# A change to a kernel

A Trainium2 kernel in Tile. Each change is traced through the code before it is run; then its result is given, and at the end why.

## The inputs

From the reference program:

~~~python
D_MODEL = 1024
BATCH = 1
SEQ = 256
DEPTH = 1
CHUNK = 64
Q_BLOCK = 128
ATT_WIDTH = D_MODEL // 2
ATT_HEAD_DIM = 64
ATT_HEADS = ATT_WIDTH // (2 * ATT_HEAD_DIM)
LRU_WIDTH = D_MODEL - ATT_WIDTH
LRU_BLOCKS = 8
LRU_BLOCK_DIM = LRU_WIDTH // LRU_BLOCKS
LRU_C = 8.0
CONV_WIDTH = 4
IN_COLS = 3 * ATT_WIDTH + 2 * LRU_WIDTH
N_EXPERTS = 32
TOP_K = 4
D_EXPERT = D_MODEL
SWIGLU_LIMIT = 7.0
SWIGLU_ALPHA = 1.702
EXPERT_BLOCK = 256
ALPHA = (2.0 * DEPTH) ** 0.25
BETA = (8.0 * DEPTH) ** -0.25
LN_EPS = 1e-5
SUBLN_EPS = 1e-5
kernel_name = "hybrid_diffattn_rglru_moe_deepnorm"
~~~

The reference program's inputs, by name, type and shape:

~~~text
x: float32 [1, 256, 1024]
ln0_g: float32 [1024]
ln0_b: float32 [1024]
w_in: float32 [1, 1024, 2560]
conv_w: float32 [1, 4, 512]
conv_b: float32 [1, 512]
w_rg_a: float32 [1, 8, 64, 64]
b_rg_a: float32 [1, 8, 64]
w_rg_x: float32 [1, 8, 64, 64]
b_rg_x: float32 [1, 8, 64]
lru_lambda: float32 [1, 512]
lam_q1: float32 [1, 64]
lam_k1: float32 [1, 64]
lam_q2: float32 [1, 64]
lam_k2: float32 [1, 64]
subln_g: float32 [1, 128]
w_out: float32 [1, 1024, 1024]
ln1_g: float32 [1, 1024]
ln1_b: float32 [1, 1024]
w_router: float32 [1, 1024, 32]
b_router: float32 [1, 32]
w_gu: float32 [1, 32, 1024, 2048]
b_gu: float32 [1, 32, 2048]
w_down: float32 [1, 32, 1024, 1024]
b_down: float32 [1, 32, 1024]
ln2_g: float32 [1, 1024]
ln2_b: float32 [1, 1024]
~~~

## The kernel

This version passes the check below. Parts that the changes do not touch are left out, as marked.

~~~python
import math
from contextlib import ExitStack
import concourse.bass as bass
import concourse.tile as tile
from concourse import mybir
from concourse._compat import with_exitstack
from concourse.masks import make_identity
F32 = mybir.dt.float32
F32R = mybir.dt.float32r
I32 = mybir.dt.int32
AF = mybir.ActivationFunctionType
OP = mybir.AluOpType
AX = mybir.AxisListType
ENG = mybir.EngineType
P = 128
D = 1024
T = 256
NT = T // P
KT = D // P
H = 4
NE = 32
CAP = 64
OCAP = 32
ALPHA = 2.0 ** 0.25
EPS = 1e-5
LAM_INIT = 0.8 - 0.6 * math.exp(-0.0)
BIG = 1e30
BIGGEST = 3.4028234663852886e38
NW1 = 12
NW2 = 7
NW3 = 2
LATE = 13
NPRE = 7
SLOTS = (0, 0, 0, 0, 0, 0, 0, 3, 0, 1, 2, 4, 0, 0, 6, 0, 0, 7, 5, 8, 9)
NH = 12
NOF = (T - CAP) // OCAP
WARM = (9, 0, 2, 2)
SB = 4
LOP = ((0, 2, 3), (1, 3), (1, 3), (0, 1, 3), (0, 1, 2, 3), (0, 2), (1,))
RING = 1024
TKW = dict(schedule_with_timeline_sim=True)
GROUPS = [[e, e + 1] for e in range(0, NE, 2)]
@with_exitstack
def trunk(ctx, tc, x, ln0_g, ln0_b, w_in, conv_w, conv_b, w_rg_a, b_rg_a, w_rg_x, b_rg_x,
          lru_lambda, lam_q1, lam_k1, lam_q2, lam_k2, subln_g, w_out, ln1_g, ln1_b,
          w_router, b_router, w_gu, b_gu, w_down, b_down, ln2_g, ln2_b, out):
    nc = tc.nc
    ctx.enter_context(tc.manual_schedule(engines={ENG.PE, ENG.SP}))
    V, A, PE, G, SP = nc.vector, nc.scalar, nc.tensor, nc.gpsimd, nc.sync
    PSUM = bass.MemoryType.PSUM
    keep = ctx.enter_context(tc.tile_pool(name="keep", bufs=1))
    wpool = ctx.enter_context(tc.tile_pool(name="wpool", bufs=NW1, reuse_waits="tile"))
    sb, sa, sr = ExitStack(), ExitStack(), ExitStack()
    pb = sb.enter_context(tc.tile_pool(name="pb", bufs=1, side="right"))
    pr = sr.enter_context(tc.tile_pool(name="pr", bufs=1, side="right"))
    pa = sa.enter_context(tc.tile_pool(name="pa", bufs=1))
    s1p, s2p = ExitStack(), ExitStack()
    psp = s1p.enter_context(tc.tile_pool(name="psp", bufs=4, space=PSUM, side="right"))
    pss = s2p.enter_context(tc.tile_pool(name="pss", bufs=2, space=PSUM))
    wpool2 = []
    def f32(ap):
        return ap.bitcast(F32)
    def ps1(name):
        return psp.tile([P, 512], F32, tag="ps", name=name)
    def ps2(name):
        return pss.tile([P, 2, 512], F32, tag="sc", name=name)
    acc = [keep.tile([P, D], F32, name=f"acc{t}") for t in range(NT)]
    def kunit(t, name, shape=(P, D)):
        return keep.tile(list(shape), F32, tag=f"K{t}", name=name)
    def unit(tag, name, shape=(P, 4, T), dtype=F32):
        return pa.tile(list(shape), dtype, tag=tag, name=name)
    def wtile(name, pool=0):
        return (wpool, *wpool2)[pool].tile([P, 2048], F32, tag=f"w{pool}", name=name)
    def load_in(c, parts=1):
        src = w_in[0][:, c * 512:(c + 1) * 512].rearrange("(j p) n -> p j n", p=P)
        ws = []
        for h in range(2):
            w = wtile(f"win{c}_{h}").rearrange("p (j n) -> p j n", j=4)
            n = 4 // parts
            for i in range(0, 4, n):
                SP.dma_start(w[:, i:i + n], src[:, 4 * h + i:4 * h + i + n])
            ws.append(w)
        return ws
    def load_out(c):
        ws = []
        for h in range(2):
            w = wtile(f"wout{c}_{h}").rearrange("p (j n) -> p j n", j=2)
            o = c * 512 + h * 256
            SP.dma_start(w, w_out[0][o:o + 256, :].rearrange("(j p) n -> p j n", p=P))
            ws.append(w)
        return ws
    def in_pair(c, jp):
        return win[c][jp // 2][:, 2 * (jp % 2):2 * (jp % 2) + 2]
    tmps = [pa.tile([P, 2, T], F32, tag="s", bufs=SB, name=f"xn{k2}") for k2 in range(SB)]
# ... lines 95 to 101 left out
    distm = pa.tile([P, 384], F32, name="distm")
    lamt = pa.tile([1, 6, 64], F32, name="lamt")
    lamr, lam2 = lamt[:, 0:4], lamt[:, 4:6]
    rows_d = pa.tile([16, P], F32, tag="rows", name="rows_d")
    rows_c = pa.tile([32, P], F32, tag="rows", name="rows_c")
    rows_1 = keep.tile([16, P], F32, name="rows_1")
    row_s = pa.tile([1, P], F32, name="row_s")
    xf = x.rearrange("b (t p) d -> p (b t) d", p=P)
    xt = [kunit(t, f"x{t}") for t in range(NT)]
    for t in range(NT):
        for n in range(2):
            SP.dma_start(xt[t][:, n * 512:(n + 1) * 512], xf[:, t, n * 512:(n + 1) * 512])
    for i, r in enumerate((ln0_g, ln0_b)):
        SP.dma_start(rows_d[8 * i:8 * i + 8, :], r.rearrange("(k c) -> k c", c=P))
    win, wout = {}, {}
    win[0] = load_in(0, 2)
    win[1] = load_in(1)
    for i, l in enumerate((lam_q1, lam_k1, lam_q2, lam_k2)):
        SP.dma_start(lamr[:, i, :], l)
    win[3] = load_in(3)
    SP.dma_start(rows_c[0:16, :], conv_w[0].rearrange("w (b c) -> (w b) c", c=P))
    SP.dma_start(rows_c[16:20, :], conv_b.rearrange("o (b c) -> (o b) c", c=P))
    SP.dma_start(rows_c[20:24, :], b_rg_a[0].rearrange("(b two) d -> b (two d)", two=2))
    SP.dma_start(rows_c[24:28, :], b_rg_x[0].rearrange("(b two) d -> b (two d)", two=2))
    SP.dma_start(rows_c[28:32, :], lru_lambda.rearrange("o (b c) -> (o b) c", c=P))
    G.memset(wg, 0.0)
    for i, w in enumerate((w_rg_a, w_rg_x)):
        s = w[0].rearrange("(b two) c d -> two c b d", two=2)
        for g in range(2):
            SP.dma_start(wg[g * 64:(g + 1) * 64, i, :, g * 64:(g + 1) * 64], s[g])
    for i, r in enumerate((ln1_g, ln1_b)):
        SP.dma_start(rows_1[8 * i:8 * i + 8, :], r[0].rearrange("(k c) -> k c", c=P))
    SP.dma_start(row_s, subln_g)
    win[2] = load_in(2)
    win[4] = load_in(4)
    wout[0] = load_out(0)
    wr = pb.tile([P, KT, NE], F32, name="wr")
    SP.dma_start(wr, w_router[0].rearrange("(j p) e -> p j e", p=P))
    br = pb.tile([1, NE], F32, name="br")
    SP.dma_start(br, b_router)
    bgu = pa.tile([P, 512], F32, tag="atto", name="bgu")
    bgs = [keep.tile([P, 512], F32R, name=f"bgu{i}") for i in range(2)]
    for q in range(4):
        SP.dma_start(bgu[q * 32:(q + 1) * 32, :], b_gu[0][:, q * 512:(q + 1) * 512])
    wout[1] = load_out(1)
    nchunk = [0]
    W = {}
    seq = [(e, h) for e in range(NE - 2) for h in range(NH)]
    seq += [(NE - 2 + i // KT, i % KT) for i in range(2 * KT)]
    seq += [(e, h) for e in (NE - 2, NE - 1) for h in range(KT, NH)]
    seq.insert(LATE * NH + KT, (LATE, NH))
    def load_chunk():
        i = nchunk[0]
        nchunk[0] += 1
        if i >= len(seq):
            return
        e, h = seq[i]
        w = wtile(f"we{e}_{h}", SLOTS[i % len(SLOTS)])
        if h < KT:
            SP.dma_start(w, w_gu[0, e][h * P:(h + 1) * P, :])
        elif h == NH:
            SP.dma_start(w[:NE, :D], b_down[0])
        else:
            w = w.rearrange("p (g n) -> p g n", g=2)
            s = w_down[0, e].rearrange("(g k p) n -> p g k n", g=2, p=P)[:, :, h - KT]
            for g in (slice(0, 1), slice(1, 2)) if i >= len(seq) - 2 else (slice(0, 2),):
                SP.dma_start(w[:, g], s[:, g])
        W[e, h] = w
    def w_dn(e, k, c0, n):
        return W[e, KT + k % 4][:, k // 4, c0:c0 + n]
    for _ in range(NPRE):
        load_chunk()
    ident = keep.tile([P, P], F32, name="ident")
    make_identity(nc, ident)
    warm = keep.tile([P, 1], F32, name="warm")
    eps_t = keep.tile([P, 1], F32, name="eps_t")
    V.memset(eps_t, EPS)
    zero_t = keep.tile([P, 1], F32, name="zero_t")
    V.memset(zero_t, 0.0)
    A.activation(warm, eps_t, AF.Sqrt)
    ones = keep.tile([P, P], F32, name="ones")
    G.memset(ones, 1.0)
    G.iota(distm[:, 0:128], pattern=[[-1, 128]], base=0, channel_multiplier=1,
           allow_small_or_imprecise_dtypes=True)
    G.iota(distm[:, 128:384], pattern=[[-1, 256]], base=128, channel_multiplier=1,
           allow_small_or_imprecise_dtypes=True)
    before = pb.tile([P, P], F32, name="before")
    G.memset(before, 1.0)
    G.affine_select(out=before, in_=before, pattern=[[1, P]], compare_op=OP.is_gt, fill=0.0,
                    base=0, channel_multiplier=-1)
    iota2 = keep.tile([P, 2, CAP], F32, name="iota2")
    G.iota(iota2, pattern=[[0, 2], [1, CAP]], base=1, channel_multiplier=0,
           allow_small_or_imprecise_dtypes=True)
    sq = {}
    def ln_var(st, name, pool):
        mv = pool.tile([P, 2], F32, tag="mv", bufs=2, name=f"mv_{name}")
        V.bn_aggr(mv, st)
        rs = pool.tile([P, 1], F32, tag="rs", bufs=2, name=f"rs_{name}")
        sq[name] = A.activation(rs, mv[:, 1:2], AF.Sqrt, bias=eps_t, scale=1.0)
        return mv, rs
    def ln_finish(st, name, pool):
        mv, rs = ln_var(st, name, pool)
        V.reciprocal(rs, rs)
        return mv, rs
    def split(hi, src, lo, eng=None, act=True):
        if act:
            A.activation(hi, src, AF.Copy)
        else:
            V.tensor_copy(hi, src)
        return (eng or V).tensor_sub(lo, src, f32(hi))
    def bcast_row(ps, rows, j, start=True, stop=True):
        PE.matmul(ps, ident[:16, j:j + 1].to_broadcast([16, P]), rows, start=start, stop=stop, skip_group_check=True)
    def small_transpose(dst, src, ps, rows):
        PE.matmul(ps[:, :rows], src, ident[:rows, :rows], start=True, stop=True)
        V.tensor_copy(dst, ps[:, :rows])
    def pieces(name):
        return [pr.tile([P, 1024], F32R, tag=tag, bufs=n, name=f"{tag}{name}") for tag, n in (("hi", 4), ("lo", 3))]
    halves = {}
    def f32hi(c, jp):
        halves[c, jp] = [t.rearrange("p (j n) -> p j n", j=2) for t in pieces(f"{c}_{jp}")]
        return halves[c, jp][0]
    def split_lo(c, jp):
        hi, lo = halves[c, jp]
        (G if jp in LOP[c] else V).tensor_sub(lo, in_pair(c, jp), f32(hi))
    def split_in(c):
        last = None
        for jp in range(4):
            hi, lo = [t.rearrange("p (j n) -> p j n", j=2) for t in pieces(f"{c}_{jp}")]
            i = split(hi, in_pair(c, jp), lo, G if jp in LOP[c] else V)
            halves[c, jp] = hi, lo
            if jp not in LOP[c]:
                last = i
        return last
    def split_out(c):
        for j in range(4):
            if (c, j) == (1, 3):
                hi = pr.tile([P, 1024], F32R, tag="hi", bufs=4, name="hio1_3")
                lo = keep.tile([P, D], F32R, tag="K1", name="loo1_3")
            else:
                hi, lo = pieces(f"o{c}_{j}")
            split(hi, wout[c][j // 2][:, j % 2], lo, G if j in LOP[5 + c] else V)
            halves[5 + c, j] = hi, lo
    lps = [ps2(f"lnb{i}") for i in range(2)]
    wps = [lps[1][:, i] for i in range(2)]
    def busy(n, ps=None):
        for i in range(n):
            PE.matmul(wps[0][:, :P] if ps is None else ps, ident, ident, start=True, stop=True)
    busy(WARM[0])
    gb = pa.tile([P, 2, KT], F32, name="gb")
    hold = pr.tile([P, 1024], F32R, tag="hi", bufs=4, name="hold")
    V.memset(f32(hold[:, 0:1]), 0.0)
    xh = pr.tile([P, KT, T], F32R, tag="xh", name="xh")
    pst = [psp.tile([P, 2, T], F32, tag="ps", name=f"xT{k2}") for k2 in range(4)]
    st0 = [pa.tile([P, 2, 6], F32, tag="st", bufs=2, name=f"st0_{t}") for t in range(NT)]
    def stats(t, h):
        V.bn_stats(st0[t][:, h], xt[t][:, h * 512:(h + 1) * 512])
    def rows_n(t, mv, rs):
        V.tensor_scalar(xt[t], xt[t], mv[:, 0:1], rs, op0=OP.subtract, op1=OP.mult)
        for k in range(KT):
            PE.transpose(pst[k // 2][:, k % 2, t * P:(t + 1) * P], xt[t][:, k * P:(k + 1) * P], ident)
    def lnb_rows(i, ks):
        for k in ks:
            bcast_row(lps[i][:, k // 4, k % 4 * P:(k % 4 + 1) * P], rows_d, i * KT + k, k % 4 == 0)
# ... lines 265 to 277 left out
    def rest(k2):
        sl = slice(2 * k2, 2 * k2 + 2)
        return V.tensor_sub(xo[:, sl], tmps[k2], f32(xh[:, sl]))
# ... lines 281 to 313 left out
    def passes(c, jp, j, k, m):
        hi, lo = halves[c, jp]
        ms = slice(m * P, (m + 1) * P)
        return (hi[:, j, ms], xh[:, k]), (hi[:, j, ms], xo[:, k]), (lo[:, j, ms], xh[:, k])
    def proj(c, ps, ks, ms=(0, 1, 2, 3)):
        for k in ks:
            for m in ms:
                for i, (a, b) in enumerate(passes(c, k // 2, k % 2, k, m)):
                    PE.matmul(ps[m // 2][:, m % 2], a, b, start=k == 0 and m % 2 == 0 and i == 0,
                              stop=k == KT - 1 and i == 2, skip_group_check=True)
    def pj(c):
        return [psp.tile([P, 2, T], F32, tag="ps", name=f"pj{c}_{h}") for h in range(2)]
# ... lines 326 to 328 left out
    ps = pj(0)
# ... lines 330 to 333 left out
    ps = pj(1)
# ... lines 335 to 343 left out
    lams = pa.tile([1, 2], F32, name="lams")
    lam1 = pa.tile([1, 1], F32, name="lam1")
    lam = pa.tile([P, 1], F32, name="lam")
    with tc.issue_after(ln_xo.ins):
        V.tensor_mul(lam2, lamr[:, 0::2, :], lamr[:, 1::2, :])
    V.tensor_reduce(lams, lam2, axis=AX.X, op=OP.add)
    A.activation(lams, lams, AF.Exp)
    V.tensor_sub(lam1, lams[:, 0:1], lams[:, 1:2])
    V.tensor_scalar(lam1, lam1, LAM_INIT, None, op0=OP.add)
    ps = ps2("ps_lam")[:, 0]
# ... lines 354 to 360 left out
    def scores(h):
# ... lines 362 to 367 left out
        s = pa.tile([P, 2, 384], F32, tag="s", bufs=SB, name=f"s{h}")
# ... lines 369 to 371 left out
        mx = pa.tile([P, 2, 2], F32, tag="mx", bufs=2, name=f"mx{h}")
        zs = pa.tile([P, 2, 2], F32, tag="zs", bufs=2, name=f"zs{h}")
# ... lines 374 to 392 left out
    pc = pa.tile([P, 8, 4], F32, name="pc")
# ... lines 394 to 406 left out
    csp = pa.tile([P, 4], F32, name="csp")
    e1 = pa.tile([P, 4], F32, name="e1")
    s1 = pa.tile([P, 4], F32, name="s1")
    z1 = pa.tile([P, 4], F32, name="z1")
    h1 = pa.tile([P, 4], F32, name="h1")
    ncsp = pa.tile([P, 4], F32, name="ncsp")
# ... lines 413 to 430 left out
    def values(ks):
        for k in ks:
            hi, lo = halves[2, k // 2]
            for t in range(NT):
                ts = slice(t * P, (t + 1) * P)
                for i, (a, b) in enumerate(((xh[:, k, ts], hi[:, k % 2]), (xo[:, k, ts], hi[:, k % 2]),
                                            (xh[:, k, ts], lo[:, k % 2]))):
                    PE.matmul(vps[t], a, b, start=k == 0 and i == 0, stop=k == KT - 1 and i == 2)
    def weights_t(h):
        ps = ps1(f"aT{h}")
        for i in range(3):
            PE.transpose(ps[:, i * P:(i + 1) * P], sm[h][:, 0, i * P:(i + 1) * P], ident)
        A.activation(sm[h][:, 1], ps[:, :384], AF.Copy)
# ... lines 444 to 452 left out
    for which, dst, bi in ((0, r_t, 5), (1, i_t, 6)):
        for h in range(2):
            ps = psp.tile([P, 2, T], F32, tag="ps", name=f"gate{which}_{h}")
# ... lines 456 to 474 left out
    V.scalar_tensor_tensor(th, a2, 1.0, th, op0=OP.add, op1=OP.mult)
# ... lines 476 to 478 left out
    gsub = pa.tile([P, 1], F32, name="gsub")
    gb1 = keep.tile([P, 2, KT], F32, name="gb1")
    ps = ps1("gb1_ps")
# ... lines 482 to 484 left out
    on = unit("U2", "on", (P, NT, H, P))
    ms = pa.tile([P, NT, H], F32, name="ms")
# ... lines 487 to 504 left out
    wrg = pb.tile([P, KT, NE], F32, name="wrg")
    wrb = pb.tile([P, KT, NE], F32, name="wrb")
    wsum = pb.tile([P, 2, NE], F32, name="wsum")
    cwb = pb.tile([P, 2, NE], F32, name="cwb")
# ... lines 509 to 512 left out
    atth = pa.tile([P, 4, T], F32R, tag="atth", name="atth")
    atto = pa.tile([P, 4, T], F32R, tag="atto", name="atto")
    for hh in range(2):
        atp = ps2(f"atp{hh}")[:, 0].rearrange("p (h t) -> p h t", h=2)
        for h in range(2):
            for qt in range(NT):
                PE.transpose(atp[:, h, qt * P:(qt + 1) * P], on[:, qt, 2 * hh + h], ident)
        hs = slice(2 * hh, 2 * hh + 2)
        A.activation(atth[:, hs], atp, AF.Identity, bias=zero_t, scale=gsub)
        att_lo = V.scalar_tensor_tensor(atto[:, hs], atp, gsub, f32(atth[:, hs]), op0=OP.mult, op1=OP.subtract)
# ... lines 523 to 533 left out
    with tc.issue_after(msq.ins):
        for h in range(2):
            hs = slice(2 * h, 2 * h + 2)
            A.activation(gl[:, hs], gps[h], AF.Gelu_apprx_tanh)
            V.tensor_mul(rec[:, hs], rec[:, hs], gl[:, hs])
            split(rech[:, hs], rec[:, hs], reco[:, hs])
    split_out(1)
    ps = ps2("cw_ps")[:, 0]
    PE.matmul(ps[:, :2 * NE], ones, wsum, start=True, stop=False, skip_group_check=True)
    PE.matmul(ps[:, NE:2 * NE], ones[0:1, :], br, start=False, stop=True, skip_group_check=True)
    V.tensor_copy(cwb, ps[:, :2 * NE].rearrange("p (a b) -> p a b", a=2))
    mix = [[ps1(f"mix{t}_{n}") for n in range(2)] for t in range(NT)]
    def out_mm(t, n, h, o, hl, first, last):
        ts, ns = slice(t * P, (t + 1) * P), slice(n * 512, (n + 1) * 512)
        for i, (a, b) in enumerate(((h[:, ts], hl[0][:, ns]), (o[:, ts], hl[0][:, ns]), (h[:, ts], hl[1][:, ns]))):
            PE.matmul(mix[t][n], a, b, start=first and i == 0, stop=last and i == 2)
    for j in range(4):
        for t in range(NT):
            for n in range(2):
                out_mm(t, n, atth[:, j], atto[:, j], halves[5, j], j == 0, False)
    def out_rec(t, n, js=range(4)):
        for j in js:
            out_mm(t, n, rech[:, j], reco[:, j], halves[6, j], False, j == 3)
    pgu, begun = [], {}
    def open_pgu():
        pgu.append(ctx.enter_context(tc.tile_pool(name="pgu", bufs=3, space=PSUM, reuse_waits="tile")))
    def begin_gu(e, w=CAP, bs=None):
        n = 2 * D * w // P
        ps = begun.pop(e, {}) if w == CAP else {}
        for b in range(n // 512) if bs is None else bs:
            if b in ps:
                continue
            ps[b] = pgu[0].tile([P, 512], F32, tag="gu", name=f"h{e}_{b}") if w == CAP else mc(f"h{e}")
            ng = P // w
            pick = keep.tile([P, ng, w], F32R, tag="pick", bufs=2, name=f"pick{e}_{b}")
            A.activation(pick, ident.rearrange("p (g c) -> p g c", g=ng)[:, :, 32 * b + e:32 * b + e + 1]
                         .to_broadcast([P, ng, w]), AF.Copy)
            for i in range(2):
                PE.matmul(ps[b], pick.rearrange("p g w -> p (g w)"), bgs[i], start=i == 0, stop=False,
                          skip_group_check=True)
        if w == CAP:
            begun[e] = ps
        return ps
    n1 = [kunit(t, f"n1_{t}") for t in range(NT)]
    rT = pr.tile([P, KT, T], F32, tag="xh", name="rT")
    sel = keep.tile([P, NT, NE], F32, name="sel")
    gate = keep.tile([P, NT, NE], F32, name="gate")
    posm = keep.tile([P, NT, NE], F32, name="posm")
    st1 = [pb.tile([P, 2, 6], F32, tag="st", bufs=2, name=f"st1_{t}") for t in range(NT)]
    def residual(t, n):
        ns = slice(n * 512, (n + 1) * 512)
        V.scalar_tensor_tensor(acc[t][:, ns], acc[t][:, ns], ALPHA, mix[t][n], op0=OP.mult, op1=OP.add)
        V.bn_stats(st1[t][:, n], acc[t][:, ns])
    def rows_t(t, n):
        ps = ps2(f"rT{t}_{n}")[:, 0] if t == 0 else ps1(f"rT{t}_{n}")
        for j in range(4):
            k = n * 4 + j
            PE.transpose(ps[:, j * P:(j + 1) * P], acc[t][:, k * P:(k + 1) * P], ident)
        return A.activation(rT[:, n * 4:n * 4 + 4, t * P:(t + 1) * P], ps.rearrange("p (j n) -> p j n", j=4), AF.Copy)
    def logits(t, ps, ks=range(KT)):
        for k in ks:
            PE.matmul(ps, rT[:, k, t * P:(t + 1) * P], wrg[:, k], start=k == 0, stop=k == KT - 1)
    def small(tag, t, n):
        return pb.tile([P, n], F32, tag=tag, bufs=2, name=f"{tag}{t}")
    L, rem = [], []
    def top4(t, ps, mv, rs):
        nm, lb = small("nm", t, 1), small("lb", t, NE)
        m, z = small("m8", t, 8), small("z", t, NE + 4)
        l, r = keep.tile([P, NE + 4], F32, name=f"L{t}"), keep.tile([P, 2], F32, name=f"rem{t}")
        L.append(l), rem.append(r)
        V.memset(l[:, NE:], -BIGGEST)
        V.tensor_scalar(nm, mv[:, 0:1], rs, -1.0, op0=OP.mult, op1=OP.mult)
# ... lines 606 to 609 left out
        V.max(m, l[:, :NE])
        V.tensor_scalar(r[:, 0:1], m[:, 0:1], -1.0, None, op0=OP.mult)
        V.memset(m[:, 4:8], -BIGGEST)
        V.match_replace(z, m, l, -BIGGEST)
        return V.tensor_tensor(sel[:, t], z[:, :NE], l[:, :NE], op=OP.not_equal)
    def normal(t, mv, rs, nm=None):
        if nm is None:
            V.tensor_scalar(n1[t], acc[t], mv[:, 0:1], rs, op0=OP.subtract, op1=OP.mult)
        else:
            A.activation(n1[t], acc[t], AF.Identity, bias=nm, scale=rs)
        G.memset(acc[t], 0.0)
# ... lines 621 to 635 left out
    rows_t(1, 0)
    s2p.close()
    open_pgu()
    begin_gu(0, CAP, (0,))
    evac = rows_t(1, 1)
    lg.append(ps1("lg1")[:, :NE])
    logits(1, lg[1])
    begin_gu(0, CAP, (1,))
    top4(0, lg[0], mv0, rs0)
    normal(0, mv0, rs0)
    pos = [ps1(f"pos{t}")[:, :NE] for t in range(NT)]
    cps = ps1("cnt_ps")
    PE.matmul(pos[0], before, sel[:, 0], start=True, stop=True)
    PE.matmul(pos[1], ones, sel[:, 0], start=True, stop=False)
    busy(WARM[2], cps[:, P:2 * P])
    top4(1, lg[1], mv1, rs1)
    PE.matmul(pos[1], before, sel[:, 1], start=False, stop=True)
    for t in range(NT):
        PE.matmul(cps[0:1, :NE], ones[:, 0:1], sel[:, t], start=t == 0, stop=t == NT - 1)
    for t in range(NT):
        placed = V.scalar_tensor_tensor(posm[:, t], pos[t], 1.0, sel[:, t], op0=OP.add, op1=OP.mult)
    begin_gu(1, CAP, (0,))
    busy(WARM[3], cps[:, P:2 * P])
    cnt = keep.tile([1, NE], I32, name="cnt")
    cpad = keep.tile([1, NE + 1], F32, name="cpad")
    cmax = keep.tile([1, NE], I32, name="cmax")
    V.memset(cpad, 0.0)
    sa.close()
    for i in range(NW2):
        wpool2.append(ctx.enter_context(tc.tile_pool(name=f"wpool{i + 2}", bufs=1, reuse_waits="tile")))
    for _ in range(NW1 - NPRE + NW2 - 1):
        load_chunk()
    s1p.close()
    sr.close()
    sb.close()
    loop = ExitStack()
    for i in range(NW3):
        wpool2.append(ctx.enter_context(tc.tile_pool(name=f"wpool{i + 2 + NW2}", bufs=1, reuse_waits="tile")))
    for _ in range(NW3 + 1):
        load_chunk()
    wk = loop.enter_context(tc.tile_pool(name="wk", bufs=2, side="right", reuse_waits="tile"))
    pdn = loop.enter_context(tc.tile_pool(name="pdn", bufs=1, space=PSUM, reuse_waits="tile", side="right"))
    pmc = loop.enter_context(tc.tile_pool(name="pmc", bufs=3, space=PSUM, reuse_waits="tile", side="right"))
    def mc(name):
        return pmc.tile([P, 512], F32, tag="mc", name=name)
    hot = []
    def gather(es, width, pm, eng, tag):
        n = len(es) * width
        S = wk.tile([P, NT, n], F32, tag=f"S{tag}", bufs=1, name=f"S{es[0]}")
        for t in range(NT):
            for i in range(len(es)):
                last = eng.tensor_scalar(S[:, t, i * width:(i + 1) * width], iota2[:, 0, 0:width], pm[:, t, i:i + 1],
                                         None, op0=OP.is_equal)
        hot.append(last)
        return S, [], tag
    def gather_mm(S, xg, tag, half):
        n = S.shape[-1]
        xg.append(wk.tile([P, 4, n], F32, tag=f"xg{tag}", bufs=2 if tag == "o" else 3, name=f"xg{half}"))
        ps = mc("xg_ps")
        ks = range(half * 4, half * 4 + 4)
        for k in ks:
            for t in range(NT):
                PE.matmul(ps[:, (k % 4) * n:(k % 4 + 1) * n], n1[t][:, k * P:(k + 1) * P], S[:, t],
                          start=t == 0, stop=t == NT - 1)
        for k in ks:
            o, s = xg[half][:, k % 4], ps[:, (k % 4) * n:(k % 4 + 1) * n]
            g, b = gb1[:, 0, k:k + 1], gb1[:, 1, k:k + 1]
            if half:
                V.tensor_scalar(o, s, g, b, op0=OP.mult, op1=OP.add)
            else:
                A.activation(o, s, AF.Identity, bias=b, scale=g)
    def gu_mm(e, xg, o, w, mid=None):
        ng = P // w
        n = 2 * D // ng
        ps = begin_gu(e, w)
        if w == CAP:
            begun.pop(e)
        nb = n // 512
        order = [(k, b) for k in range(KT - 2) for b in range(nb)]
        order += [(k, b) for b in range(nb) for k in range(KT - 2, KT)]
        for i, (k, b) in enumerate(order):
            if i == 3 * nb and mid:
                mid()
            for g in range(ng):
                c0 = g * n + b * 512
                PE.matmul(ps[b][g * w:(g + 1) * w], xg[k // 4][:, k % 4, o:o + w],
                          W[e, k][:, c0:c0 + 512],
                          start=False, stop=k == KT - 1, skip_group_check=True)
        return ps
    def swiglu(e, ps, b, g):
        ns = slice(b * 256, (b + 1) * 256)
        l = wk.tile([P, 256], F32, tag="l", name=f"l{e}")
        s = wk.tile([P, 256], F32, tag="sg", name=f"sg{e}")
        V.tensor_scalar(g[:, ns], ps[b][:, 0::2], 7.0, None, op0=OP.min)
        A.activation(s, g[:, ns], AF.Sigmoid, scale=1.702)
        V.tensor_scalar(l, ps[b][:, 1::2], 7.0, -7.0, op0=OP.min, op1=OP.max)
        V.scalar_tensor_tensor(l, l, 1.0, g[:, ns], op0=OP.add, op1=OP.mult)
        V.tensor_mul(g[:, ns], l, s)
    def act_t(e, g, b, at):
        ps = mc(f"actT_ps{e}")
        for c in range(2):
            PE.transpose(ps[:, c * P:(c + 1) * P], g[:, (2 * b + c) * P:(2 * b + c + 1) * P], ident)
        A.activation(at, ps[:, :2 * P].rearrange("p (c n) -> p c n", c=2), AF.Copy)
    def gtile(e):
        return wk.tile([P, 512], F32, tag="g", bufs=1, name=f"g{e}")
    def down_mm(e, at, ps):
        for k in (0, 4, 1, 5, 2, 6, 3, 7):
            for n in range(2):
                gs = slice((n + e) % 2 * CAP, (n + e) % 2 * CAP + CAP)
                PE.matmul(ps[n][gs], at[:, k % 4, k // 4 * CAP:(k // 4 + 1) * CAP], w_dn(e, k, n * 512, 512),
                          start=k == 0, stop=k == KT - 1, skip_group_check=True)
    def dtiles(e):
        return [pdn.tile([P, 512], F32, tag=f"dn{n}", name=f"y{e}_{n}") for n in range(2)]
    def ytile(e, n):
        return wk.tile([P, 512], F32, tag=f"y{n}", bufs=1, name=f"ysb{e}_{n}")
    def gate_rows(e):
        sg = wk.tile([P, NT, 3 * CAP], F32, tag="sgate", bufs=1, name=f"sgate{e}")
        for i in range(3):
            for t in range(NT):
                o = e + i % 2
                G.tensor_scalar(sg[:, t, i * CAP:(i + 1) * CAP], iota2[:, 0], posm[:, t, o:o + 1],
                                gate[:, t, o:o + 1], op0=OP.is_equal, op1=OP.mult)
        return sg
    def gate_t(e, sg):
        ps = mc(f"gt_ps{e}").rearrange("p (n t) -> p n t", n=2)
        for n in range(2):
            for t in range(NT):
                PE.transpose(ps[:, n, t * P:(t + 1) * P], sg[:, t, n * CAP:n * CAP + P], ident)
        gt = wk.tile([P, 2, T], F32, tag="gtT", bufs=1, name=f"gtT{e}")
        A.activation(gt, ps, AF.Copy)
        return gt
    def combine(t, n, y, gt, pp):
        PE.matmul(pp, gt[:, n, t * P:(t + 1) * P], y, start=True, stop=True)
        ns = slice(n * 512, (n + 1) * 512)
        V.tensor_add(acc[t][:, ns], acc[t][:, ns], pp)
    def shifted(e, i):
        pm = wk.tile([P, NT, 1], F32, tag="pm", name=f"pm{e}_{i}")
        V.tensor_scalar(pm, posm[:, :, e:e + 1], -float(CAP + i * OCAP), None, op0=OP.add)
        return pm
    def more_up(e, i, aof):
        xg = gather([e], OCAP, shifted(e, i), V, "o")
        for half in range(2):
            gather_mm(*xg, half)
        g = gtile(e) if e < NE - 1 else wk.tile([P, 512], F32, tag="xgg", bufs=3, name=f"go{e}")
        swiglu(e, gu_mm(e, xg[1], 0, OCAP), 0, g)
        act_t(e, g, 0, aof[:, i])
    def more_down(e, i, aof):
        pm = shifted(e, i)
        ng, n = P // OCAP, 256
        sg = wk.tile([P, NT, P], F32, tag="l", name=f"sgateo{e}")
        for t in range(NT):
            for g in range(ng):
                V.tensor_scalar(sg[:, t, g * OCAP:(g + 1) * OCAP], iota2[:, 0, 0:OCAP], pm[:, t, 0:1],
                                gate[:, t, e:e + 1], op0=OP.is_equal, op1=OP.mult)
        ps = mc(f"gto_ps{e}")
        for t in range(NT):
            PE.transpose(ps[:, t * P:(t + 1) * P], sg[:, t], ident)
        gt = wk.tile([P, T], F32, tag="sg", name=f"gtTo{e}")
        A.activation(gt, ps[:, :T], AF.Copy)
        ps = mc(f"yo{e}")
        for k in range(KT):
            for g in range(ng):
                PE.matmul(ps[g * OCAP:(g + 1) * OCAP, :n], aof[:, i, k % 2, k // 2 * OCAP:(k // 2 + 1) * OCAP],
                          w_dn(e, k, g * n, n), start=k == 0, stop=k == KT - 1, skip_group_check=True)
        y = wk.tile([P, n], F32, tag="l", name=f"yo{e}")
        A.activation(y, ps[:, :n], AF.Copy)
        for t in range(NT):
            for g in range(ng):
                gs, ns = slice(g * OCAP, (g + 1) * OCAP), slice(g * n, (g + 1) * n)
                pp = mc(f"cbo{e}_{t}_{g}")
                PE.matmul(pp[:, :n], gt[gs, t * P:(t + 1) * P], y[gs, :], start=True, stop=True)
                V.tensor_add(acc[t][:, ns], acc[t][:, ns], pp[:, :n])
    def levels(cv, f, e, aof):
        with tc.If(cv > CAP, preferred_fallthrough_block=False):
            f(e, 0, aof)
            with tc.If(cv > CAP + OCAP, preferred_fallthrough_block=False):
                f(e, 1, aof)
                f(e, 2, aof)
                with tc.If(cv > CAP + 3 * OCAP, preferred_fallthrough_block=False):
                    for i in range(3, NOF):
                        f(e, i, aof)
    def value(ap):
        return nc.values_load(ap, engines=[ENG.PE, ENG.DVE, ENG.Activation], min_val=0, max_val=T)
    aof = wk.tile([P, NOF, 2, P], F32, bufs=1, name="aof")
    def overflow(e):
        with tc.If(value(cmax[0:1, e:e + 1]) > CAP, preferred_fallthrough_block=False):
            if e > 0:
                levels(value(cnt[0:1, e - 1:e]), more_down, e - 1, aof)
            levels(value(cnt[0:1, e:e + 1]), more_up, e, aof)
            if e == NE - 1:
                levels(value(cnt[0:1, e:e + 1]), more_down, e, aof)
    where = {e: (i, j) for i, g in enumerate(GROUPS) for j, e in enumerate(g)}
    xgs = {}
    def need(i, eng, half):
        if i < len(GROUPS):
            es = GROUPS[i]
            if i not in xgs:
                xgs[i] = gather(es, CAP, posm[:, :, es[0]:es[-1] + 1], eng, "g")
            gather_mm(*xgs[i], half)
    def start_acc(n):
        ns = slice(n * 512, (n + 1) * 512)
        gT = wk.tile([NE, T], F32, tag="l", name=f"gT{n}")
        rows = wk.tile([16, P], F32, tag="sg", name=f"rows{n}")
        G.tensor_scalar(rows, rows_1, ALPHA, None, op0=OP.mult)
        ps = mc(f"gT{n}")
        for t in range(NT):
            PE.transpose(ps[:NE, t * P:(t + 1) * P], gate[:, t], ident)
        V.tensor_copy(gT, ps[:NE, :T])
        pg = mc(f"g1_{n}")
        for k in range(4):
            bcast_row(pg[:, k * P:(k + 1) * P], rows, 4 * n + k, k == 0)
        for t in range(NT):
            tmp = gtile(f"x{n}_{t}")
            ab = mc(f"ab{n}_{t}")
            V.tensor_mul(tmp, n1[t][:, ns], pg)
            PE.matmul(ab, gT[:, t * P:(t + 1) * P], W[LATE, NH][:NE, ns], start=True, stop=False, skip_group_check=True)
            for k in range(4):
                bcast_row(ab[:, k * P:(k + 1) * P], rows, KT + 4 * n + k, False)
            V.tensor_add(tmp, tmp, ab)
            V.tensor_add(acc[t][:, ns], acc[t][:, ns], tmp)
    need(0, V, 0)
    S0 = hot[0]
    V.tensor_copy(cnt, cps[0:1, :NE])
    V.tensor_copy(cpad[:, 1:NE + 1], cps[0:1, :NE])
    V.tensor_tensor(cmax, cpad[:, 0:NE], cpad[:, 1:NE + 1], op=OP.max)
    with tc.issue_after(evac.ins), tc.issue_after(sq["ln1_1"].ins), tc.issue_after(S0.ins):
        for t in range(NT):
            A.activation(L[t], L[t], AF.Exp, bias=rem[t][:, 0:1], scale=1.0)
            V.tensor_mul(L[t][:, :NE], L[t][:, :NE], sel[:, t])
            V.tensor_reduce(rem[t][:, 1:2], L[t][:, :NE], axis=AX.X, op=OP.add)
            V.reciprocal(rem[t][:, 1:2], rem[t][:, 1:2])
            V.tensor_scalar(gate[:, t], L[t][:, :NE], rem[t][:, 1:2], None, op0=OP.mult)
    def ahead(e, h):
        while nchunk[0] < min(len(seq), NH * e + h + (e > LATE or (e == LATE and h == NH)) + len(SLOTS)):
            load_chunk()
    def first(e):
        gi, gj = where[e]
        ps = gu_mm(e, xgs[gi][1], gj * CAP, CAP, None if e else lambda: need(0, V, 1))
        ahead(e, KT)
        g = gtile(e)
        for b in range(2):
            swiglu(e, ps, b, g)
        return g
    def turned(e, g, tag="actT", bufs=1):
        at = wk.tile([P, 4, P], F32, tag=tag, bufs=bufs, name=f"actT{e}")
        for b in range(2):
            act_t(e, g, b, at[:, 2 * b:2 * b + 2])
        return at
    def finish(t):
        if pend:
            for n in range(2):
                combine(t, n, pend[0][n], pend[1], mc(f"cb{e}_{n}"))
    pend = None
    overflow(0)
    for e in range(NE - 1):
        if e > 1:
            overflow(e)
        g = first(e)
        finish(e % 2)
        if e % 2 == 0:
            sg = gate_rows(e)
        else:
            gt = gate_t(e, sg)
        need(where[e][0] + 1, G, where[e][1])
        at = turned(e, g)
        if e == LATE:
            for n in range(2):
                start_acc(n)
        if e % 2 == 0:
            ps = dtiles(e)
        if e < NE - 2:
            if e == 0:
                overflow(1)
            down_mm(e, at, ps)
            ahead(e, NH)
        if e % 2:
            pend = [ytile(e, n) for n in range(2)], gt
            for n in range(2):
                A.activation(pend[0][n], ps[n], AF.Copy)
    e = NE - 1
    g = first(e)
    overflow(e)
    fps = [[mc(f"fin{t}_{n}") if (t, n) == (1, 1) else
            pgu[0].tile([P, 512], F32, tag="gu", name=f"fin{t}_{n}") for n in range(2)] for t in range(NT)]
    for t in range(NT):
        for n in range(2):
            PE.matmul(fps[t][n], ident, acc[t][:, n * 512:(n + 1) * 512], start=True, stop=False)
            if t == 1:
                PE.matmul(fps[t][n], pend[1][:, n, P:], pend[0][n], start=False, stop=False)
    gt = gate_t(e, sg)
    at2 = turned(e, g, "xgg", 3)
    down_mm(e - 1, at, ps)
    lnc = [kunit(i, n) for i, n in enumerate(("g2b", "b2b"))]
    for i, row in enumerate((ln2_g, ln2_b)):
        SP.dma_start(lnc[i], row.to_broadcast([P, D]))
    down_mm(e, at2, ps)
    of = out.rearrange("b (t p) d -> p (b t) d", p=P)
    y = [ytile(e, n) for n in range(2)]
    st2 = [wk.tile([P, 2, 6], F32, tag="st2", name=f"st2_{t}") for t in range(NT)]
    def scaled_rows(t, n):
        ns = slice(n * 512, (n + 1) * 512)
        mv, rs = ln2[t]
        V.scalar_tensor_tensor(acc[t][:, ns], fps[t][n], mv[:, 0:1], lnc[0][:, ns], op0=OP.subtract, op1=OP.mult)
        V.scalar_tensor_tensor(acc[t][:, ns], acc[t][:, ns], rs, lnc[1][:, ns], op0=OP.mult, op1=OP.add)
    with tc.manual_schedule(engines={ENG.DVE, ENG.Activation}):
        A.activation(warm, eps_t, AF.Sqrt)
        A.activation(y[0], ps[0], AF.Copy)
        V.tensor_copy(y[1], ps[1])
        for t in range(NT):
            for n in range(2):
                PE.matmul(fps[t][n], gt[:, n, t * P:(t + 1) * P], y[n], start=False, stop=True)
        ln2 = []
        for t in range(NT):
            for n in range(2):
                V.bn_stats(st2[t][:, n], fps[t][n])
                if (t, n) == (1, 0):
                    V.reciprocal(ln2[0][1], ln2[0][1])
            ln2.append(ln_var(st2[t], f"ln2_{t}", wk))
        ns = slice(512, 1024)
        mv, rs = ln2[1]
        nm = wk.tile([P, 1], F32, bufs=1, name="nm")
        a = acc[1][:, ns]
        V.scalar_tensor_tensor(acc[0][:, :512], fps[0][0], ln2[0][0][:, 0:1], lnc[0][:, :512],
                               op0=OP.subtract, op1=OP.mult)
        V.reciprocal(rs, rs)
        V.tensor_scalar(nm, mv[:, 0:1], rs, -1.0, op0=OP.mult, op1=OP.mult)
        A.activation(a, fps[1][1], AF.Identity, bias=nm, scale=rs)
        G.tensor_mul(a, a, lnc[0][:, ns])
        G.tensor_add(a, a, lnc[1][:, ns])
        V.scalar_tensor_tensor(acc[0][:, :512], acc[0][:, :512], ln2[0][1], lnc[1][:, :512], op0=OP.mult, op1=OP.add)
        scaled_rows(0, 1)
        scaled_rows(1, 0)
    for t, n in ((0, 0), (0, 1), (1, 0), (1, 1)):
        ns = slice(n * 512, (n + 1) * 512)
        SP.dma_start(of[:, t, ns], acc[t][:, ns])
    loop.close()
_INS = ['x', 'ln0_g', 'ln0_b', 'w_in', 'conv_w', 'conv_b', 'w_rg_a', 'b_rg_a', 'w_rg_x', 'b_rg_x',
        'lru_lambda', 'lam_q1', 'lam_k1', 'lam_q2', 'lam_k2', 'subln_g', 'w_out', 'ln1_g', 'ln1_b',
        'w_router', 'b_router', 'w_gu', 'b_gu', 'w_down', 'b_down', 'ln2_g', 'ln2_b']
_OUTS = [((1, 256, 1024), 'float32')]
def kernel(**inputs):
# ... lines 977 to 980 left out
    from concourse.bass_utils import run_bass_kernel_spmd as _run
    nc = _bacc.Bacc("TRN2", target_bir_lowering=False, num_devices=1, dynamic_dma_scratch_size=RING)
    arrays, args = {}, []
    for name in _INS:
        a = _np.ascontiguousarray(inputs[name])
        arrays[f"in_{name}_dram"] = a
        args.append(nc.dram_tensor(f"in_{name}_dram", a.shape, _mybir.dt.from_np(a.dtype), kind="ExternalInput").ap())
    for i, (shape, dtype) in enumerate(_OUTS):
        dt = _mybir.dt.from_np(_np.dtype(dtype))
        args.append(nc.dram_tensor(f"out_{i}_dram", shape, dt, kind="ExternalOutput").ap())
# ... lines 991 to 995 left out
~~~

## The check

Each version is built for the chip and then run in the instruction-level simulator with its race detector on. The run must end, and the outputs must be finite and agree with the reference within bounds. A version can fail by a data race, a semaphore race, a deadlock, NaN or inf, wrong values, a read of memory that it has not written, or a refusal by the build. The simulator fills memory that was never written with NaN and refuses most reads of bytes that still belong to an earlier tile. Tile gives a tile its slot at its first write; tiles of one tag take their slots in the order in which the code first writes them, while other ready work may be reordered; a deadlock over slots is found when the kernel is built.

## Change 1, to the kernel above

~~~diff
--- before.py
+++ after.py
@@ -34,6 +34,7 @@
 SLOTS = (0, 0, 0, 0, 0, 0, 0, 3, 0, 1, 2, 4, 0, 0, 6, 0, 0, 7, 5, 8, 9)
 NH = 12
 NOF = (T - CAP) // OCAP
+FIN = (10, 12)
 WARM = (9, 0, 2, 2)
 SB = 4
 LOP = ((0, 2, 3), (1, 3), (1, 3), (0, 1, 3), (0, 1, 2, 3), (0, 2), (1,))
@@ -145,7 +146,7 @@
         SP.dma_start(bgu[q * 32:(q + 1) * 32, :], b_gu[0][:, q * 512:(q + 1) * 512])
     wout[1] = load_out(1)
     nchunk = [0]
-    W = {}
+    W, late = {}, []
     seq = [(e, h) for e in range(NE - 2) for h in range(NH)]
     seq += [(NE - 2 + i // KT, i % KT) for i in range(2 * KT)]
     seq += [(e, h) for e in (NE - 2, NE - 1) for h in range(KT, NH)]
@@ -153,8 +154,6 @@
     def load_chunk():
         i = nchunk[0]
         nchunk[0] += 1
-        if i >= len(seq):
-            return
         e, h = seq[i]
         w = wtile(f"we{e}_{h}", SLOTS[i % len(SLOTS)])
         if h < KT:
@@ -164,9 +163,16 @@
         else:
             w = w.rearrange("p (g n) -> p g n", g=2)
             s = w_down[0, e].rearrange("(g k p) n -> p g k n", g=2, p=P)[:, :, h - KT]
-            for g in (slice(0, 1), slice(1, 2)) if i >= len(seq) - 2 else (slice(0, 2),):
-                SP.dma_start(w[:, g], s[:, g])
+            if i >= len(seq) - 2:
+                late.append((w, s))
+            else:
+                SP.dma_start(w, s)
         W[e, h] = w
+        if len(late) == 2:
+            for n, parts in ((0, (2, 2)), (1, (2, 1))):
+                for (w, s), step in zip(late, parts):
+                    for g in range(0, 2, step):
+                        SP.dma_start(w[:, g:g + step, n * 512:(n + 1) * 512], s[:, g:g + step, n * 512:(n + 1) * 512])
     def w_dn(e, k, c0, n):
         return W[e, KT + k % 4][:, k // 4, c0:c0 + n]
     for _ in range(NPRE):
@@ -555,15 +561,16 @@
         for j in js:
             out_mm(t, n, rech[:, j], reco[:, j], halves[6, j], False, j == 3)
     pgu, begun = [], {}
+    sgu, smc = ExitStack(), ExitStack()
     def open_pgu():
-        pgu.append(ctx.enter_context(tc.tile_pool(name="pgu", bufs=3, space=PSUM, reuse_waits="tile")))
+        pgu.append(sgu.enter_context(tc.tile_pool(name="pgu", bufs=3, space=PSUM, reuse_waits="tile")))
     def begin_gu(e, w=CAP, bs=None):
         n = 2 * D * w // P
         ps = begun.pop(e, {}) if w == CAP else {}
         for b in range(n // 512) if bs is None else bs:
             if b in ps:
                 continue
-            ps[b] = pgu[0].tile([P, 512], F32, tag="gu", name=f"h{e}_{b}") if w == CAP else mc(f"h{e}")
+            ps[b] = pgu[-1].tile([P, 512], F32, tag="gu", name=f"h{e}_{b}") if w == CAP else mc(f"h{e}")
             ng = P // w
             pick = keep.tile([P, ng, w], F32R, tag="pick", bufs=2, name=f"pick{e}_{b}")
             A.activation(pick, ident.rearrange("p (g c) -> p g c", g=ng)[:, :, 32 * b + e:32 * b + e + 1]
@@ -675,9 +682,9 @@
         load_chunk()
     wk = loop.enter_context(tc.tile_pool(name="wk", bufs=2, side="right", reuse_waits="tile"))
     pdn = loop.enter_context(tc.tile_pool(name="pdn", bufs=1, space=PSUM, reuse_waits="tile", side="right"))
-    pmc = loop.enter_context(tc.tile_pool(name="pmc", bufs=3, space=PSUM, reuse_waits="tile", side="right"))
+    pmc = [smc.enter_context(tc.tile_pool(name="pmc", bufs=3, space=PSUM, reuse_waits="tile", side="right"))]
     def mc(name):
-        return pmc.tile([P, 512], F32, tag="mc", name=name)
+        return pmc[-1].tile([P, 512], F32, tag="gu", name=name)
     hot = []
     def gather(es, width, pm, eng, tag):
         n = len(es) * width
@@ -714,8 +721,8 @@
         order = [(k, b) for k in range(KT - 2) for b in range(nb)]
         order += [(k, b) for b in range(nb) for k in range(KT - 2, KT)]
         for i, (k, b) in enumerate(order):
-            if i == 3 * nb and mid:
-                mid()
+            if mid:
+                mid(i)
             for g in range(ng):
                 c0 = g * n + b * 512
                 PE.matmul(ps[b][g * w:(g + 1) * w], xg[k // 4][:, k % 4, o:o + w],
@@ -738,12 +745,14 @@
         A.activation(at, ps[:, :2 * P].rearrange("p (c n) -> p c n", c=2), AF.Copy)
     def gtile(e):
         return wk.tile([P, 512], F32, tag="g", bufs=1, name=f"g{e}")
-    def down_mm(e, at, ps):
-        for k in (0, 4, 1, 5, 2, 6, 3, 7):
+    def down_part(e, at, ps, k, n):
+        gs = slice((n + e) % 2 * CAP, (n + e) % 2 * CAP + CAP)
+        PE.matmul(ps[n][gs], at[:, k % 4, k // 4 * CAP:(k // 4 + 1) * CAP], w_dn(e, k, n * 512, 512),
+                  start=k == 0, stop=k == KT - 1, skip_group_check=True)
+    def down_mm(e, at, ps, j):
+        for k in (j, j + 4):
             for n in range(2):
-                gs = slice((n + e) % 2 * CAP, (n + e) % 2 * CAP + CAP)
-                PE.matmul(ps[n][gs], at[:, k % 4, k // 4 * CAP:(k // 4 + 1) * CAP], w_dn(e, k, n * 512, 512),
-                          start=k == 0, stop=k == KT - 1, skip_group_check=True)
+                down_part(e, at, ps, k, n)
     def dtiles(e):
         return [pdn.tile([P, 512], F32, tag=f"dn{n}", name=f"y{e}_{n}") for n in range(2)]
     def ytile(e, n):
@@ -776,7 +785,7 @@
         xg = gather([e], OCAP, shifted(e, i), V, "o")
         for half in range(2):
             gather_mm(*xg, half)
-        g = gtile(e) if e < NE - 1 else wk.tile([P, 512], F32, tag="xgg", bufs=3, name=f"go{e}")
+        g = gtile(e)
         swiglu(e, gu_mm(e, xg[1], 0, OCAP), 0, g)
         act_t(e, g, 0, aof[:, i])
     def more_down(e, i, aof):
@@ -819,11 +828,16 @@
     aof = wk.tile([P, NOF, 2, P], F32, bufs=1, name="aof")
     def overflow(e):
         with tc.If(value(cmax[0:1, e:e + 1]) > CAP, preferred_fallthrough_block=False):
+            if e == NE - 1:
+                for t in range(NT):
+                    V.memset(acc[t], 0.0)
             if e > 0:
                 levels(value(cnt[0:1, e - 1:e]), more_down, e - 1, aof)
             levels(value(cnt[0:1, e:e + 1]), more_up, e, aof)
             if e == NE - 1:
                 levels(value(cnt[0:1, e:e + 1]), more_down, e, aof)
+                for t in range(NT):
+                    fin(t, ident, acc[t])
     where = {e: (i, j) for i, g in enumerate(GROUPS) for j, e in enumerate(g)}
     xgs = {}
     def need(i, eng, half):
@@ -868,9 +882,9 @@
     def ahead(e, h):
         while nchunk[0] < min(len(seq), NH * e + h + (e > LATE or (e == LATE and h == NH)) + len(SLOTS)):
             load_chunk()
-    def first(e):
+    def first(e, mid=None):
         gi, gj = where[e]
-        ps = gu_mm(e, xgs[gi][1], gj * CAP, CAP, None if e else lambda: need(0, V, 1))
+        ps = gu_mm(e, xgs[gi][1], gj * CAP, CAP, mid)
         ahead(e, KT)
         g = gtile(e)
         for b in range(2):
@@ -890,7 +904,7 @@
     for e in range(NE - 1):
         if e > 1:
             overflow(e)
-        g = first(e)
+        g = first(e, None if e else lambda i: i == 6 and need(0, V, 1))
         finish(e % 2)
         if e % 2 == 0:
             sg = gate_rows(e)
@@ -906,29 +920,45 @@
         if e < NE - 2:
             if e == 0:
                 overflow(1)
-            down_mm(e, at, ps)
+            for j in range(4):
+                down_mm(e, at, ps, j)
             ahead(e, NH)
         if e % 2:
             pend = [ytile(e, n) for n in range(2)], gt
             for n in range(2):
                 A.activation(pend[0][n], ps[n], AF.Copy)
+    smc.close()
+    sgu.close()
+    pgu.append(loop.enter_context(tc.tile_pool(name="pend", bufs=2, space=PSUM, reuse_waits="tile")))
+    pmc.append(pgu[-1])
+    pfin = loop.enter_context(tc.tile_pool(name="pfin", bufs=1, space=PSUM, reuse_waits="tile"))
+    fps = [[pfin.tile([P, 512], F32, tag=f"fin{t}_{n}", name=f"fin{t}_{n}") for n in range(2)] for t in range(NT)]
+    def fin(t, a, b, ns=range(2), start=False, stop=False):
+        for n in ns:
+            PE.matmul(fps[t][n], a if a is ident else a[:, n, t * P:(t + 1) * P],
+                      b[n] if a is not ident else b[:, n * 512:(n + 1) * 512],
+                      start=start, stop=stop, skip_group_check=True)
+    todo = [lambda t=t, n=n: fin(t, ident, acc[t], (n,), True) for t in range(NT) for n in range(2)]
+    todo += [lambda n=n: fin(1, pend[1], pend[0], (n,)) for n in range(2)]
     e = NE - 1
-    g = first(e)
-    overflow(e)
-    fps = [[mc(f"fin{t}_{n}") if (t, n) == (1, 1) else
-            pgu[0].tile([P, 512], F32, tag="gu", name=f"fin{t}_{n}") for n in range(2)] for t in range(NT)]
-    for t in range(NT):
-        for n in range(2):
-            PE.matmul(fps[t][n], ident, acc[t][:, n * 512:(n + 1) * 512], start=True, stop=False)
-            if t == 1:
-                PE.matmul(fps[t][n], pend[1][:, n, P:], pend[0][n], start=False, stop=False)
+    g = first(e, lambda i: i in FIN and todo.pop(0)())
+    down_mm(e - 1, at, ps, 0)
+    todo.pop(0)()
     gt = gate_t(e, sg)
     at2 = turned(e, g, "xgg", 3)
-    down_mm(e - 1, at, ps)
+    for j in range(1, 4):
+        down_mm(e - 1, at, ps, j)
+        if todo:
+            todo.pop(0)()
+    overflow(e)
     lnc = [kunit(i, n) for i, n in enumerate(("g2b", "b2b"))]
     for i, row in enumerate((ln2_g, ln2_b)):
         SP.dma_start(lnc[i], row.to_broadcast([P, D]))
-    down_mm(e, at2, ps)
+    down_mm(e, at2, ps, 0)
+    down_mm(e, at2, ps, 1)
+    for n in range(2):
+        for k in (2, 6, 3, 7):
+            down_part(e, at2, ps, k, n)
     of = out.rearrange("b (t p) d -> p (b t) d", p=P)
     y = [ytile(e, n) for n in range(2)]
     st2 = [wk.tile([P, 2, 6], F32, tag="st2", name=f"st2_{t}") for t in range(NT)]
@@ -942,8 +972,7 @@
         A.activation(y[0], ps[0], AF.Copy)
         V.tensor_copy(y[1], ps[1])
         for t in range(NT):
-            for n in range(2):
-                PE.matmul(fps[t][n], gt[:, n, t * P:(t + 1) * P], y[n], start=False, stop=True)
+            fin(t, gt, y, stop=True)
         ln2 = []
         for t in range(NT):
             for n in range(2):
~~~

### Trace

1. Diff in order.
- `FIN=(10,12)` is new.
- `load_chunk` loses its early return and gains `late`; it splits the last two w_down loads into n-halves in tag w0.
- `pgu` and `pmc` move to stacks `sgu` and `smc`. `mc` uses tag "gu" of `pmc[-1]`, and `begin_gu` uses `pgu[-1]`.
- `mid` becomes `mid(i)`.
- `down_mm` is cut into parts by `j`.
- `more_up` always uses `gtile`.
- `overflow(31)` zeroes `acc`, adds its share and calls `fin`.
- After the loop both PSUM pools close. "pend" (2 banks) and "pfin" (4 tags) open.
- The tail interleaves `todo`, and `overflow(31)` moves later.

2. Can `seq[i]` run past the end? len(seq) = 360+16+8+1 = 385. The fixed calls are 7, then 12-7+7-1 = 11, then 3, making 21. Every other printed call is in `ahead`, capped by `min(len(seq), ...)`, so the last i is 384.

3. The late tiles. i=383 gives 383%21 = 5, slot tag 0; i=384 gives 6, also tag 0. SLOTS has 12 zeros and NW1 is 12, so these two reuse i=362 and 363, which are (30,1) and (30,2) once the insertion at 164 is counted. `ahead(30, KT)` reaches 385 after `gu_mm(30)` has been written, so the old readers stand earlier on PE. Tile 383 is first written before 384, which is tile order. The DMAs are n=0: one each; n=1: one for 383, two for 384. They cover g 0..1 and columns 0..1023 of both. Their readers, `w_dn(31, 2/6/3/7)`, come afterwards, and `len(late) == 2` holds only at the last call.

4. PSUM before the close: pgu 3 left, pdn 2 and pmc 3 right, 8 banks. `smc.close()` removes the top of the right side and `sgu.close()` the only left pool. Afterwards pend 2 + pfin 4 + pdn 2 = 8. Does a live tile sit in a closed pool? `pend` holds wk tiles, `ps` is in pdn, and `begun` is popped by each `gu_mm` at CAP. None does. `loop.close()` unwinds pfin, pend, pdn, wk, which is LIFO on each side.

5. `mid`. For CAP, n=1024 and nb=2, so `order` has 12+4 = 16 entries. For e=0, i==6 equals the old 3*nb, before k=4 needs `xg[1]`. A middle expert passes None. For e=31 the calls at i=10 and 12 pop two items.

6. `todo` has 4 identity items and 2 pend items, 6 in all. Pops: 2 in `first`, 1 after `down_mm(...,0)`, 3 for j=1..3. All six run before `overflow(31)`. Each bank's first write is `fin(t, ident, acc[t], (n,), True)` over 512 columns and 128 partitions; later ones have start=False. The PSUM page of the Trainium skill says `first_mm` clears only its own bank's quadrants, so interleaving with h31 or y30 in other banks does no harm. `fin(1, pend[1], pend[0])` reads `a[:, n, P:2P]`, the old `pend[1][:, n, P:]`. t=0 of pend was combined by `finish(0)` at e=30.

7. Slot of "gtT", bufs=1. `pend[1]` is gtT29, and `gate_t(31)` writes gtT31 before the code reaches the two pend items. PE is manual: gt transposes, actT0, actT1, down j=1, fin(1,1), down j=2, fin pend 0, down j=3, fin pend 1. The Activation copy into gtT31 must await the last of these. Does PE wait for that copy? gt_ps31 holds one of the two "gu" slots and actT0 the other, once swiglu has released h31_0 and h31_1. actT1 needs a slot, and it can come from actT0 alone. That release is the copy into `at2`, on Activation.

8. Is that copy stuck behind the gtT31 copy? At this point only PE and SP are under `manual_schedule`; the Activation/DVE block opens later. Other ready work may be reordered, and the copy into `at2` needs only its tag "xgg" slot: 3 slots, two for group 15, the group 14 tiles finished by `gu_mm(29)`. It can go first. PE then reaches both pend fins, gtT29 is released and gtT31 is filled. The chain has no cycle, but it rests on that freedom, as an Activation held in code order would lock.

9. `overflow(31)` with two slots: `gather_mm` takes one tile at a time. OCAP gives n=512, one h tile, then one actT tile, so at most two. In `more_down` each tile is evacuated by ACT or DVE before long. gt_ps31 is released by then, since its copy needs only the PE work written earlier.

10. `gtile(31)` in `more_up`, tag "g" bufs=1: g31's readers are the transposes of `turned`, now written before the If. aof is its own tag. W[30,*] and W[31,*] are not overwritten, because no load follows. n1 is read by `gather_mm` before `lnc` takes K0/K1.

11. Arithmetic of the If. acc was already added by identity. `V.memset(acc[t], 0.0)` follows those reads (a WAR that Tile tracks), overflow sums land in acc, and `fin(t, ident, acc[t])` adds them with start=False. If not taken, nothing is added or lost. `fin` is bound before the only call that uses it. The memset runs on DVE, one of the engines that loaded the value.

12. Down parts. e=30, n=0 uses rows 0:64 and e=31 uses 64:128, different quadrants, so `start` at k==0 clears only its own. Order (0,4),(1,5), then per n (2,6,3,7): every k once, start first, stop at 7. For e=30 all four j run, j=0 before `gate_t` and the rest after; the `at` tile "actT" is untouched since at2 uses "xgg".

13. The final `fin(t, gt, y, stop=True)` reads gtT31 and ysb31, written above it. In the manual block Activation reads fps[1][1] while DVE goes on to fps[0][1] and fps[1][0]; the tags give separate banks, so no bank × quadrant meeting.

14. Weighing. Counts, banks, columns and accumulation flags agree. The riskiest access is the late read of gtT29 against the single gtT slot. It is closed by `A.activation(at, ...)` being free to go ahead of the gtT31 copy, which frees a PSUM slot for actT1. A pass is forecast, with a slot deadlock as the remaining risk.

Verdict before the run: it passes the check (chance of passing: 80 in 100).

### Result

The version passed the check.

## Why change 1 passed

A near version deadlocked:

~~~text
DeadlockException: Deadlock detected!
Tile g2b_37432 (needed by I-37434, InstDMACopy from kernel.py::956) is waiting for a slot of tag 'K0' of pool 'keep' (bufs=1); all of that tag's slots are held by n1_0_1213.
Tile go31_36502 (needed by I-35988, BassTileConditionalBlock from kernel.py::830) is waiting for a slot of tag 'xgg' of pool 'wk' (bufs=3); only 1 of that tag's slots is held (by actT31_35952), but this control-flow block can't start until as many are free as its body uses.
If the tiles on a line above must be live at the same time, raise bufs= for their tag or give some of them another tag.
  line 1020, in kernel: with _tile.TileContext(nc, **TKW) as tc:
~~~

From that version to this one:

~~~diff
--- before.py
+++ after.py
@@ -786,5 +786,5 @@
         for half in range(2):
             gather_mm(*xg, half)
-        g = gtile(e) if e < NE - 1 else wk.tile([P, 512], F32, tag="xgg", bufs=3, name=f"go{e}")
+        g = gtile(e)
         swiglu(e, gu_mm(e, xg[1], 0, OCAP), 0, g)
         act_t(e, g, 0, aof[:, i])
~~~

The easiest place to break is the tail. Change 1 moves `overflow(e)` for e=31 behind `at2 = turned(e, g, "xgg", 3)`, while `down_mm(e, at2, ps, 0)` and the later parts still read `at2` after the block. So `actT31` holds one of the three "xgg" slots across the whole conditional block.

The near version still drew `go31` from "xgg" inside `more_up`. Its message says that only one slot is held, by `actT31_35952`, but that the block can't start until as many are free as its body uses. `NOF` is 6, so the body writes `go31` six times. That it therefore counts all three slots is likely, since the number is not printed. `actT31` is released only by matmuls behind the block, which closes the cycle. The K0 line follows from it: `gather_mm` in the same block reads `n1`, so `n1_0` keeps its slot from `g2b`.

`g = gtile(e)` moves that tile to tag "g", bufs=1. There `g31` has its last readers, the transposes in `turned`, before the block, so the one slot can be free when it starts. In the earlier kernel `overflow(e)` stood before `turned`: `g31` was live and `actT31` not yet written, so "xgg" was right there. The deciding rule, that a block waits for all slots its body uses, comes from the message.

On a chip. No chip run of this version is shown, and a pass in the simulator leaves that open.

The trace in hindsight. The forecast was right. Step 10 decided it: `g31` is last read by the transposes of `turned`, written before the If. One clause of step 10 is false: by step 3's own count, the loads up to i=384 reuse the slots of i=361 to 363, so `W[30,0]` to `W[30,2]` are already overwritten. That is harmless, because the block reads only `W[30,8]` to `W[30,11]` of expert 30, through `more_down`. The trace is also incomplete: it never noted that `actT31` stays live across the block, nor that a block needs its slots free before it starts, so it missed why "xgg" would fail. Step 14 ranked `gtT29` as the riskiest access. Step 8 rested partly on a guess about how Activation is reordered; the pass shows that the build found a working order for gtT31 and `actT31`. Step 9's two-slot count for the "gu" tag is consistent with the build. Whether the run took the overflow branch is not shown.

To carry over. When a conditional block is moved past the write of a tile that is read after it on an engine under `manual_schedule`, check every tag its body allocates: the slots it uses must all be free without waiting on readers behind the block.
